# A change to a kernel

A Trainium2 kernel in raw Bass. Each change is traced through the code before it is run; then its result is given, and at the end why.

## The inputs

From the reference program:

~~~python
D_MODEL = 1024
BATCH = 1
SEQ = 512
DEPTH = 2
CHUNK = 64
N_A_LAYERS = DEPTH // 2
N_B_LAYERS = DEPTH - N_A_LAYERS
A_WIDTH = 2 * D_MODEL
A_GROUP_LEN = 128
A_HEAD_CH = 128
A_HEADS = A_WIDTH // A_HEAD_CH
B_HEAD_DIM = 64
B_HEADS = D_MODEL // B_HEAD_DIM
B_WIDTH = B_HEADS * B_HEAD_DIM
B_PREV_CHUNKS = 8
B_BAND = (B_PREV_CHUNKS + 1) * CHUNK
B_LEFT_PAD = B_PREV_CHUNKS * CHUNK
REL_CLIP = 256
N_REL = 2 * REL_CLIP + 1
EPS = 1e-6
NEG_INF = -1e30
DEPTH_2 = 1
HG_HEADS = 8
HG_DIM = 128
HG_WIDTH = HG_HEADS * HG_DIM
HG_CHUNK = 32
MLA_HEADS = 8
QK_NOPE = 128
QK_ROPE = 64
QK_DIM = QK_NOPE + QK_ROPE
V_DIM = 128
Q_LORA = 3 * D_MODEL // 8
KV_LORA = D_MODEL // 4
MLA_WIDTH = MLA_HEADS * V_DIM
Q_BLOCK = 128
ROPE_THETA = 10000.0
N_BRANCH = 2
IN_SPLITS = (HG_WIDTH, HG_WIDTH, HG_WIDTH, HG_WIDTH,
             Q_LORA, KV_LORA, QK_ROPE, MLA_WIDTH,
             N_BRANCH * D_MODEL)
IN_COLS = sum(IN_SPLITS)
_drawn_inputs = setup_inputs
def setup_inputs(seed=0):
    out = dict(first_inputs(seed))
    for name, value in second_inputs(seed + 1).items():
        if name != "x":
            out[name + "_2"] = value
    return out
def setup_inputs(seed=0):
    import zlib
    import numpy as np
    out = dict(_drawn_inputs(seed))
    spreads = {}
    factors = {'a_norm_g': 3.305,
     'a_ln_g': 8.0,
     'a_ln_b': 8.0,
     'kv_norm_g': 8.0,
     'b_norm_g': 8.0,
     'final_norm_g': 2.71,
     'norm_g_2': 5.962,
     'b_gate_2': 8.0,
     'lb_logits_2': 8.0,
     'hg_norm_g_2': 28.646,
     'q_a_g_2': 8.0,
     'kv_a_g_2': 8.0,
     'final_norm_g_2': 7.745}
    for name, (base, spread) in spreads.items():
        noise = np.random.default_rng([zlib.crc32(name.encode()), seed]).standard_normal(out[name].shape)
        drawn = base * np.exp(spread * noise) if base else spread * noise
        out[name] = __import__('jax').numpy.asarray(drawn.astype(out[name].dtype))
    for name, factor in factors.items():
        out[name] = (out[name] * factor).astype(out[name].dtype)
    return out
~~~

## The kernel

This version passes the check below. Parts that the changes do not touch are left out, as marked.

~~~python
from contextlib import ExitStack
import numpy as np
import concourse.bass as bass
from concourse import mybir
F32 = mybir.dt.float32
F32R = mybir.dt.float32r
U32 = mybir.dt.uint32
ALU = mybir.AluOpType
ACT = mybir.ActivationFunctionType
P = 128
S = 512
D = 1024
KT = D // P
TT = S // P
AW = 2048
AH = AW // P
# ... lines 17 to 19 left out
HH = 8
# ... lines 21 to 32 left out
SLAB = 1024
# ... lines 34 to 73 left out
QW = [P * (q + 1) for q in range(TT)]
# ... lines 75 to 83 left out
    def __init__(self, sem, names, rounds=1, prime=0):
        self.sem, self.names, self.rounds, self.prime = sem, list(names), rounds, prime
        self.n, self.next = len(self.names), 0
        assert len(set(self.names)) == self.n
    def did(self, name):
        assert self.names[self.next % self.n] == name, (name, self.names[self.next % self.n])
        self.next += 1
        return self.sem
    def at(self, name, r=0):
        return (r + self.prime) * self.n + (self.names.index(name) + 1)
    def all(self):
        return (self.rounds + self.prime) * self.n
def build(nc, xt, w, vecs, ws, bs, relx, fins, consts, masks_hg, masks_ml, xs, rel_tab, tk, out):
    ctx = ExitStack()
    with ctx:
        def sb(name, shape, dt, where=ctx):
            return where.enter_context(nc.sbuf_tensor(name, shape, dt))
        def sem(name):
            return ctx.enter_context(nc.semaphore(name))
        vec = sb("vec", [P, NVEC], F32)
        cst = sb("cst", [P, 2 * P + 1], F32)
        ident, ones, eps = cst[:, 0:P], cst[:, P:2 * P], cst[:, 2 * P:2 * P + 1]
# ... lines 106 to 108 left out
        raw = sb("raw", [P, 2, SLAB], F32)
        whi = sb("whi", [P, 4, SLAB], F32R)
        wlo = sb("wlo", [P, 4, SLAB], F32R)
        hhi = sb("hhi", [P, KT, S], F32R)
        hlo = sb("hlo", [P, KT, S], F32R)
        with ExitStack() as scope:
            x0 = sb("x0", [P, KT, S], F32, scope)
            mzg = sb("mzg", [P, KT, S], F32, scope)
        yhi = sb("yhi", [P, AH, S], F32R)
# ... lines 118 to 122 left out
        ylo = sb("ylo", [P, AH, S], F32R)
# ... lines 124 to 136 left out
        with ExitStack() as scope:
# ... lines 138 to 140 left out
            diag = sb("diag", [P, 2, S], F32, scope)
# ... lines 142 to 201 left out
        def av_at(q, half, t, side):
            return av[q][:, 4 * half:4 * half + 4, t, BD * side:BD * (side + 1)]
        hv = [u[:, 0:KT, :].rearrange("p h (t v) -> p h t v", v=P) for u in (yhi, ylo)]
# ... lines 205 to 233 left out
        banks = ctx.enter_context(nc.psum_tensor("banks", [P, 8 * S], F32))
        bank = [banks[:, i * S:(i + 1) * S] for i in range(8)]
        mixes = [banks[:, (4 + 2 * q) * S:(6 + 2 * q) * S].rearrange("p (t g v) -> p t g v", t=TT, v=P) for q in range(2)]
        raw_loaded = [sem("raw_loaded0"), sem("raw_loaded1")]
        hi_done = sem("hi_done")
        lo_done = sem("lo_done")
        slab_used = sem("slab_used")
        ld_vec, ld_cst, ld_bs, ld_wt = sem("ld_vec"), sem("ld_cst"), sem("ld_bs"), sem("ld_wt")
        zeros = sem("zeros")
        ld_first, first_hi, first_lo = sem("ld_first"), sem("first_hi"), sem("first_lo")
        ld_x = [sem(f"ld_x0_{p}") for p in range(KT // 2)]
        ld_x1, ld_tab, ld_hm, ld_mm, ld_x3, ld_fin = sem("ld_x1"), [sem("ld_tab0"), sem("ld_tab1")], sem("ld_hm"), sem("ld_mm"), sem("ld_x3"), sem("ld_fin")
        st_x, st_rel, st_out = sem("st_x"), sem("st_rel"), sem("st_out")
        st_t, ld_t = [sem("st_t0"), sem("st_t1")], [sem("ld_t0"), sem("ld_t1")]
        all_steps = []
        def steps(name, names, rounds=1, prime=0):
            s = Steps(sem(name), names, rounds, prime)
            all_steps.append(s)
# ... lines 252 to 254 left out
        proP = steps("pro_pe", ["tok", "wide"])
        proA = steps("pro_act", [f"{n}{t}" for j in range(TT) for n in ("hi", "sq") for t in (2 * j, 2 * j + 1)]
                     + ["exp", "tok", "wide"])
        pieces = [f"{n}{t}" for j in range(TT) for n in ("lo", "acc") for t in (2 * j, 2 * j + 1)]
        pieces.remove("acc0")
        proV = steps("pro_dve", pieces + ["max", "sub0", "sub1", "mean", "inv", "sum", "lbinv", "low", "high", "minus",
                                          "diag"])
# ... lines 262 to 264 left out
        nbP = steps("nb_pe", ["tok", "wide"])
        nbA = steps("nb_act", ["root"] + numbered("hi", 2 * KT))
        nbV = steps("nb_dve", ["mean", "inv", "diag", "full0"]
                    + [name for k in range(1, 2 * KT) for name in (f"full{k}", f"lo{k - 1}")] + [f"lo{2 * KT - 1}"])
        n2P = steps("n2_pe", ["tok", "wide"])
        n2A = steps("n2_act", ["root"] + numbered("hi", KT))
        n2V = steps("n2_dve", ["mean", "inv", "part", "eps", "inv2", "both", "diag", "full0"]
# ... lines 272 to 277 left out
        vaV = steps("va_dve", ["mask", "ones", "aggr", "eps", "inv", "shift"])
        uzP = steps("uz_pe", ["rows", "mix0", "mix1"], 8, prime=1)
        uzA = steps("uz_act", ["vhi", "whi", "u0", "u1", "mixed0", "mixed1", "z0", "z1"], 8, prime=1)
        uzV = steps("uz_dve", ["norm", "vlo", "wlo", "bb"] + [f"{n}{q}" for q in range(2)
                    for n in ("affine", "shift", "gate", "y", "yhi", "ylo")], 8, prime=1)
        w1A = steps("w1_act", ["sq", "hi"], KT)
        w1V = steps("w1_dve", ["x", "acc", "lo"], KT)
        avP = steps("av_pe", numbered("v", TT - 1), 2)
        avA = steps("av_act", numbered("hi", TT), 2)
        avV = steps("av_dve", numbered("lo", TT), 2)
# ... lines 288 to 294 left out
        auV = steps("au_dve", ["plo0", "plo1", "sum1", "sum0", "y", "yhi", "ylo"], PAIRS)
# ... lines 296 to 298 left out
        hvP = steps("hv_pe", numbered("v", TT - 1), 2)
        hvA = steps("hv_act", numbered("hi", TT), 2)
        hvV = steps("hv_dve", numbered("lo", TT), 2)
        hpA = steps("hp_act", ["q", "f", "log", "eb", "en", "ed", "fac", "khi", "kohi", "qhi", "qbhi"], HH)
# ... lines 303 to 312 left out
        dnP = steps("dn_pe", ["tok", "wide"])
        dnA = steps("dn_act", numbered("sq", QL + KL) + ["kp", "root", "wide0", "wide1"] + numbered("hi", QL + KL))
        dnV = steps("dn_dve", ["q1", "q2", "k1"] + ["turn"] + numbered("cross", 4) + ["sum", "mean", "inv", "kplo", "diag"]
# ... lines 316 to 330 left out
        mtV = steps("mt_dve", ["plo", "y", "yhi", "ylo"], MH)
# ... lines 332 to 339 left out
        w3V = steps("w3_dve", ["x0"] + [name for t in range(1, TT) for name in (f"x{t}", f"gain{t - 1}")]
# ... lines 341 to 349 left out
        def sum_bank(u):
            return bank[2] if u < HH - 1 else bank[6]
        def f32(ap):
            return ap.bitcast(F32)
        def parts(slab):
            if slab in RING:
                return whi[:, RING[slab] % 4, :], wlo[:, RING[slab] % 4, :]
            tiles = slice(2 * slab[1], 2 * slab[1] + 2)
            return [u[:, tiles, :].rearrange("p k n -> p (k n)") for u in (yhi, ylo)]
        low_half = [u[:, 0:KT, :].rearrange("p (m j) n -> p m (j n)", j=2) for u in (yhi, ylo)]
        w3_parts = (low_half, (whi, wlo))
        block = ctx.enter_context(nc.Block())
        @block.sync
        def _(sp):
            def table(q, head):
                rows = rel_tab[head, :, :]
                sp.dma_start(tab[:, q, 0:S - BD], rows[:, 0:S - BD]).then_inc(ld_tab[q], 16)
                sp.dma_start(tab[BD:P, q, S - BD:S], rows[BD:P, S - BD:S]).then_inc(ld_tab[q], 16)
            for n in range(NSLAB):
                width = slab_width(n)
                if n == 0:
                    sp.dma_start(x0[:, 0:1, :], xt[:, 0:1, :]).then_inc(ld_x[0], 16)
                    sp.dma_start(raw[:, 0, 0:S], w[0, :, 0:S]).then_inc(ld_first, 16)
                    sp.dma_start(x0[:, 1:2, :], xt[:, 1:2, :]).then_inc(ld_x[0], 16)
                    sp.dma_start(raw[:, 0, S:SLAB], w[0, :, S:SLAB]).then_inc(raw_loaded[0], 16)
                    continue
                if n < TT:
                    sp.dma_start(x0[:, 2 * n:2 * n + 2, :], xt[:, 2 * n:2 * n + 2, :]).then_inc(ld_x[n], 16)
                for q in range(2):
                    if n == AT["av", 2]:
                        sp.wait_ge(st_rel, 16)
                        sp.wait_ge(atM.sem, atM.all())
                        table(q, q)
                    for i in range(PAIRS - 1):
                        if n == AT["az", i] + 7:
                            sp.wait_ge(asV.sem, asV.at(f"max{q}", i))
                            table(q, 2 * i + 2 + q)
                for m in range(KT):
                    if n == AT["pa", m] + 7:
                        sp.wait_ge(mcV.sem, mcV.at("part", m))
                        sp.dma_start(tk[m, :, :], mcg[:, m % 2, :]).then_inc(st_t[m % 2], 16)
                    if m < 2 and n == AT["qk", MH - 1] + 6 + m:
                        sp.wait_ge(slab_used, AT["qk", MH - 1] + 1)
                        sp.wait_ge(st_t[m % 2], 16 * (KT // 2))
                        sp.dma_start(mgt[:, m % 2, :], tk[m, :, :]).then_inc(ld_t[m % 2], 16)
                    if m >= 2 and RING.get(LOADS[n]) == RING["pb", m - 2] + 5:
                        sp.wait_ge(mgV.sem, mgV.at("sum", m - 2))
                        sp.dma_start(mgt[:, m % 2, :], tk[m, :, :]).then_inc(ld_t[m % 2], 16)
                if n >= 2:
                    sp.wait_ge(lo_done, n - 1)
                sp.dma_start(raw[:, n % 2, 0:width], w[n, :, 0:width]).then_inc(raw_loaded[n % 2], 16)
            for t in range(TT):
                sp.wait_ge(w3V.sem, w3V.at(f"high{t}"))
                sp.dma_start(out[t, :, S:D], x[:, TT + t, :]).then_inc(st_out, 16)
            sp.wait_ge(st_out, 32 * TT)
        @block.gpsimd
        def _(pool):
            pool.wait_ge(first_hi, 1)
            nc.gpsimd.tensor_tensor(wlo[:, 0, 0:S], raw[:, 0, 0:S], f32(whi[:, 0, 0:S]), ALU.subtract).then_inc(first_lo, 1)
            for n in range(NSLAB):
                width, begin = slab_width(n), S if n == 0 else 0
                pool.wait_ge(hi_done, n + 1)
                hi, lo = parts(LOADS[n])
                nc.gpsimd.tensor_tensor(lo[:, begin:width], raw[:, n % 2, begin:width], f32(hi[:, begin:width]),
                                        ALU.subtract).then_inc(lo_done, 1)
        @block.tensor
        def _(pe):
            prime(pe, [uzP])
            def mm3(dst, a, b, first, last):
                nc.tensor.matmul(dst, a[0], b[0], start=first, stop=False)
                nc.tensor.matmul(dst, a[1], b[0], start=False, stop=False)
                return nc.tensor.matmul(dst, a[0], b[1], start=False, stop=last)
            def slab(name, i, dst, rhs, first=True, last=True, between=None, tiles=None, offset=0, heads=None,
                     ks=range(KT)):
                hi, lo = parts((name, i))
                pe.wait_ge(lo_done, LD[name, i] + 1)
                for k in ks:
                    if tiles:
                        pe.wait_ge(tiles.sem, tiles.at(f"lo{offset + k}"))
                    if heads:
                        pe.wait_ge(heads.sem, heads.at("ylo", k))
                    a = [t[:, k * P:(k + 1) * P] for t in (hi, lo)]
                    b = [t[:, k, :] for t in rhs]
                    done = mm3(dst[:, :], a, b, first and k == 0, last and k == KT - 1)
                    if k == KT - 1:
                        done.then_inc(slab_used, 1)
# ... lines 436 to 438 left out
            y_lower = (yhi[:, 0:KT, :], ylo[:, 0:KT, :])
            y_upper = (yhi[:, KT:AH, :], ylo[:, KT:AH, :])
            def mean_squares():
                pe.wait_ge(proV.sem, proV.at(f"acc{KT - 1}"))
                pe.wait_ge(ld_cst, 16)
                for t in range(TT):
                    tok = nc.tensor.matmul(bank[7][:, t:t + 1], acc0[:, t * P:(t + 1) * P], ones[:, 0:1], start=True,
                                           stop=True)
                tok.then_inc(proP.did("tok"), 1)
            def token_wide():
                pe.wait_ge(proV.sem, proV.at("diag"))
                pe.wait_ge(vA.sem, vA.at(f"gelu{TT - 1}", 0))
                nc.tensor.matmul(bank[3], ones, r0[:, 1, :], start=True, stop=True).then_inc(proP.did("wide"), 1)
# ... lines 452 to 472 stand in the diff
                            if k == 0 and r == 1 and t == TT - 1:
                                pe.wait_ge(proV.sem, proV.at("mean"))
                            if k == 0 and r == 2 and t == TT - 1:
                                pe.wait_ge(proA.sem, proA.at("wide"))
                            a = [u[:, k, t * P:(t + 1) * P] for u in y_upper]
                            b = [u[:, n % 4, (k % 2) * S:(k % 2 + 1) * S] for u in (whi, wlo)]
                            done = mm3(bank[4 * (r % 2) + t], a, b, k == 0, k == KT - 1)
                    done.then_inc(slab_used, 1)
# ... lines 481 to 485 left out
            for i in range(0, 8):
# ... lines 487 to 495 left out
                pe.wait_ge(uzV.sem, uzV.at("wlo", i))
# ... lines 497 to 500 left out
                for q in range(2):
                    pe.wait_ge(uzV.sem, uzV.at(f"affine{q}", i - 1))
                    cols = slice(q * P, (q + 1) * P)
# ... lines 504 to 515 left out
            for m in range(KT):
                if m == 0:
                    pe.wait_ge(uzV.sem, uzV.at("ylo1", 3))
                if m == 1:
                    pe.wait_ge(uzA.sem, uzA.all())
                if m >= 2:
                    pe.wait_ge(w1V.sem, w1V.at("x", m - 2))
                slab("w1", 2 * m, bank[2 * (m % 2)], y_lower, last=False)
                for k in range(KT):
# ... lines 525 to 556 stand in the diff
                pe.wait_ge(akV.sem, akV.at("qlo", i))
                if i >= 1:
                    pe.wait_ge(auV.sem, auV.at("plo1", i - 1))
                for t in (1, 2, 0, 3):
                    if t == 3 and i >= 1:
                        pe.wait_ge(auV.sem, auV.at("sum1", i - 1))
                    for a, b, first, last in ((qhi, khi, True, False), (qlo, khi, False, False), (qhi, klo, False, True)):
                        for q in range(2):
                            rows, c = slice(BD * q, BD * (q + 1)), AB[q] + AQ[q][t]
                            done = nc.tensor.matmul(banks[:, c:c + QW[t]], a[rows, t * P:(t + 1) * P], b[rows, 0:QW[t]],
                                                    start=first, stop=last)
                            if last and t == 3:
                                done.then_inc(asP.did(f"s{q}"), 1)
# ... lines 570 to 587 left out
            for i in range(PAIRS):
                if i >= 2:
                    pe.wait_ge(auV.sem, auV.at("sum0", i - 2))
                slab("ak", i, bank[0], y_lower, tiles=nbV if i == 0 else None)
# ... lines 592 to 594 left out
                slab("aq", i, bank[1], y_upper, tiles=nbV if i == 0 else None, offset=KT)
                if i == 0:
                    at_values(1)
                    pe.wait_ge(avV.sem, avV.at(f"lo{TT - 1}", 1))
# ... lines 599 to 601 left out
                slab("az", i, bank[1], y_upper)
            done_keys, last_key = range(KT - 1), [KT - 1]
            pe.wait_ge(auV.sem, auV.at("ylo", PAIRS - 2))
            pe.wait_ge(auV.sem, auV.at("sum0", PAIRS - 2))
            slab("w2", 0, bank[0], h, ks=done_keys)
            at_turned(PAIRS - 1)
            pe.wait_ge(asA.sem, asA.at("z", PAIRS - 1))
            slab("w2", 1, bank[1], h, ks=done_keys)
            at_attended(PAIRS - 1)
            slab("w2", 2, bank[3], h, ks=done_keys)
            pe.wait_ge(auV.sem, auV.all())
            for m in range(3):
                slab("w2", m, bank[W2B[m]], h, ks=last_key)
            slab("w2", 3, bank[W2B[3]], h)
            for m in range(4, KT):
                pe.wait_ge(w2V.sem, w2V.at(f"x{m - 4}"))
                slab("w2", m, bank[W2B[m % 4]], h)
            def values(half):
# ... lines 620 to 642 stand in the diff
                    pe.wait_ge(w2V.sem, w2V.all())
                for g, acc in enumerate((nacc, naccb)):
                    tok = nc.tensor.matmul(bank[0][:, g * TT + t:g * TT + t + 1], acc[:, t * P:(t + 1) * P],
                                           ones[:, 0:1], start=True, stop=True)
                if t == TT - 1:
                    tok.then_inc(n2P.did("tok"), 1)
# ... lines 649 to 656 left out
            def hg_diagonal(s, t):
                if t == 0:
                    pe.wait_ge(hpV.sem, hpV.at("qlo", s))
                    if s >= 1:
                        pe.wait_ge(htV.sem, htV.at("diag", s - 1))
                cols = slice(t * P, (t + 1) * P)
                last = mm3(bank[5][:, cols], [u[:, cols] for u in hks], [u[:, t, 0:P] for u in hqxs], True, True)
                if t == TT - 1:
                    last.then_inc(htP.did("diag"), 1)
            def hg_cross(s, t):
# ... lines 667 to 671 left out
                cols = slice(t * P, (t + 1) * P)
                last = mm3(banks[:, 6 * S + t * 2 * P:6 * S + t * 2 * P + CROSS], [u[:, cols] for u in hkos],
# ... lines 674 to 676 left out
            def hg_square(u):
                pe.wait_ge(hoV.sem, hoV.at("sqlo", u))
                if u < HH - 1:
                    pe.wait_ge(htA.sem, htA.at("z", u + 1))
                else:
                    pe.wait_ge(htV.sem, htV.at("far", u))
                nc.tensor.matmul(sum_bank(u), hones[:, :], hsqhi[:, :], start=True, stop=False)
                nc.tensor.matmul(sum_bank(u), hones[:, :], hsqlo[:, :], start=False, stop=True).then_inc(hoP.did("ms"), 1)
# ... lines 685 to 694 left out
            def hg_updates(s, k):
                if k == 1 and s >= 1:
                    hg_square(s - 1)
# ... lines 698 to 724 left out
            for r in range(HH):
# ... lines 726 to 732 left out
                if r == 1:
                    pe.wait_ge(hvV.sem, hvV.all())
# ... lines 735 to 743 left out
                if r == 0:
                    pe.wait_ge(n2V.sem, n2V.all())
# ... lines 746 to 765 left out
            def ml_project(r):
                n = AT["qk", r]
                pe.wait_ge(lo_done, n + 1)
# ... lines 769 to 807 left out
            def ml_values(p):
                n = AT["uv", p]
                pe.wait_ge(lo_done, n + 1)
# ... lines 811 to 837 left out
            pe.wait_ge(dnV.sem, dnV.at("diag"))
            for g, b in enumerate((6, 3)):
                wide = nc.tensor.matmul(bank[b], ones, ddiag[:, g, :], start=True, stop=True)
            wide.then_inc(dnP.did("wide"), 1)
# ... lines 842 to 885 left out
            for m in range(KT):
                if m >= 2:
                    pe.wait_ge(mgV.sem, mgV.at("b", m - 2))
                slab("pb", m, bank[m % 2], y_upper, heads=mtV if m == 0 else None)
# ... lines 890 to 896 left out
            def out_group(at, ks=range(KT)):
                g, t = GROUPS[at]
                pe.wait_ge(lo_done, max(LD["w3", TT * g + c] for c in range(TT)) + 1)
                rows = slice(t * P, (t + 1) * P)
                for k in ks:
                    if at == 0:
                        pe.wait_ge(mgV.sem, mgV.at("lo", k))
                    last = mm3(bank[W3B[at]], (mgh[:, k, rows], mgl[:, k, rows]),
                               [u[:, :, k * P:(k + 1) * P] for u in w3_parts[g]], k == 0, k == KT - 1)
                if KT - 1 in ks:
# ... lines 907 to 916 left out
        def _(act):
# ... lines 918 to 922 left out
            def cut():
# ... lines 924 to 929 left out
                if slab in KEPT:
                    act.wait_ge(slab_used, AT["pa", KT - 1] + 1)
                elif RING[slab] >= 4:
                    act.wait_ge(slab_used, AT[FREED[RING[slab] - 4]] + 1)
                begin = S if n == 0 else 0
# ... lines 935 to 942 stand in the diff
                    cut()
                for t in (2 * j, 2 * j + 1):
                    act.wait_ge(ld_x[j], 32 if t == 1 else 16)
                    if t == 1:
# ... lines 947 to 952 stand in the diff
                    nc.scalar.activation(sq0[:, t % 2, :], x0[:, t, :], ACT.Square).then_inc(proA.did(f"sq{t}"), 1)
            act.wait_ge(proV.sem, proV.at("sub1"))
            nc.scalar.activation(lb[:, 1:3, :], lb[:, 1:3, :], ACT.Exp).then_inc(proA.did("exp"), 1)
            for r in range(4):
                for j in range(4):
                    if r or j:
                        cut()
                    if r == 1 and j == 1:
                        act.wait_ge(proP.sem, proP.at("wide"))
                        nc.scalar.activation(r0[:, 0, :], bank[3], ACT.Copy).then_inc(proA.did("wide"), 1)
                    k = 4 * r + j - 6
                    if 0 <= k < KT:
                        act.wait_ge(n0[2].sem, n0[2].at(f"full{k}"))
                        nc.scalar.activation(hhi[:, k, :], full0[:, k % 3, :], ACT.Copy).then_inc(n0[1].did(f"hi{k}"), 1)
                if r == 0:
                    act.wait_ge(proV.sem, proV.at("inv"))
                    nc.scalar.activation(rtok[:, 2, :], rtok[:, 1, :], ACT.Sqrt).then_inc(proA.did("tok"), 1)
                    act.wait_ge(proA.sem, proA.at("tok"))
# ... lines 971 to 984 left out
            for i in range(0, 8):
# ... lines 986 to 988 left out
                nc.scalar.activation(vhi[:, :, :], vraw[:, :, bass.ds(i * 2 * P, 2 * P)],
                                     ACT.Copy).then_inc(uzA.did("vhi"), 1)
                act.wait_ge(ld_wt, 32 * i + 32)
                nc.scalar.activation(wts[:, :, 0, :], wt[:, :, :], ACT.Copy).then_inc(uzA.did("whi"), 1)
# ... lines 993 to 995 left out
                act.wait_ge(uzV.sem, uzV.at("wlo", i))
# ... lines 997 to 1001 left out
                for q in range(2):
                    act.wait_ge(uzP.sem, uzP.at(f"mix{q}", i))
                    act.wait_ge(uzV.sem, uzV.at(f"ylo{q}", i - 1))
                    nc.scalar.activation(mt[:, q, :].rearrange("p (t v) -> p t v", v=P), mixes[q][:, :, 1, :], ACT.Copy,
# ... lines 1006 to 1011 left out
            act.dma_start(x[:, :, :], xt).then_inc(ld_x1, 16)
            for m in range(KT):
                cut()
                cut()
                act.wait_ge(w1V.sem, w1V.at("x", m))
                if m >= 2:
                    act.wait_ge(w1V.sem, w1V.at("acc", m - 2))
                nc.scalar.activation(nsq[:, m % 2, :], x[:, m, :], ACT.Square).then_inc(w1A.did("sq"), 1)
                nc.scalar.activation(hhi[:, m, :], x[:, m, :], ACT.Copy, scale=col("kv_g", m)).then_inc(w1A.did("hi"), 1)
            def at_values(half):
                for t in range(TT):
                    if t < TT - 1:
                        act.wait_ge(avP.sem, avP.at(f"v{t}", half))
# ... lines 1025 to 1031 left out
            def keys(i):
# ... lines 1033 to 1035 left out
                nc.scalar.activation(khi[:, :], bank[0], ACT.Copy).then_inc(akA.did("khi"), 1)
            def queries(i):
                used("aq", i)
                nc.scalar.activation(qhi[:, :], bank[1], ACT.Copy, scale=BD ** -0.5).then_inc(akA.did("qhi"), 1)
            def turned(i):
                for q in range(2):
                    act.wait_ge(auP.sem, auP.at(f"t{q}", i))
                    nc.scalar.activation(phi[:, q, :], banks[:, AB[q]:AB[q] + SW], ACT.Copy).then_inc(auA.did(f"phi{q}"), 1)
            def lower_terms(i):
                for q in (1, 0):
# ... lines 1046 to 1049 left out
                    nc.scalar.activation(ao[to, :], bank[AO[i][q]][of, :], ACT.Copy).then_inc(auA.did(f"low{q}"), 1)
# ... lines 1051 to 1064 left out
            act.wait_ge(nbV.sem, nbV.at("inv"))
            nc.scalar.activation(rt1[:, 2, :], rt1[:, 1, :], ACT.Sqrt).then_inc(nbA.did("root"), 1)
            cut()
            for k in range(2 * KT):
# ... lines 1069 to 1072 left out
                act.wait_ge(nbV.sem, nbV.at(f"full{k}"))
                to = yhi[:, k, :]
                nc.scalar.activation(to, nfull[:, k % 3, :], ACT.Copy).then_inc(nbA.did(f"hi{k}"), 1)
# ... lines 1076 to 1106 left out
            def hg_values(half):
                for t in range(TT):
                    if t < TT - 1:
                        act.wait_ge(hvP.sem, hvP.at(f"v{t}", half))
# ... lines 1111 to 1118 left out
            act.wait_ge(n2V.sem, n2V.at("both"))
            nc.scalar.activation(rt2[:, 6:8, :], rt2[:, 4:6, :], ACT.Sqrt).then_inc(n2A.did("root"), 1)
            cut()
            for k in range(KT):
                act.wait_ge(n2V.sem, n2V.at(f"full{k}"))
                nc.scalar.activation(hhi[:, k, :], nfull[:, k % 3, :], ACT.Copy).then_inc(n2A.did(f"hi{k}"), 1)
# ... lines 1125 to 1127 left out
            act.wait_ge(n2V.sem, n2V.all())
            def hg_square(u):
                if u >= 1:
                    act.wait_ge(hoV.sem, hoV.at("ylo", u - 1))
                act.wait_ge(htP.sem, htP.at("o", u))
                nc.scalar.activation(ho[:, 0, :], bank[3], ACT.Square).then_inc(hoA.did("sq"), 1)
                act.wait_ge(hoA.sem, hoA.at("sq", u))
                act.wait_ge(hpV.sem, hpV.at("k", min(u + 1, HH - 1)))
                nc.scalar.activation(hsqhi[:, :], ho[:, 0, :], ACT.Copy).then_inc(hoA.did("sqhi"), 1)
# ... lines 1137 to 1149 left out
            def hg_keys(s):
# ... lines 1151 to 1153 left out
                nc.scalar.activation(hkts[0][:, :, :], bank[4][:, 0:3 * P].rearrange("p (t d) -> p t d", d=P),
                                     ACT.Copy).then_inc(htA.did("kthi"), 1)
# ... lines 1156 to 1264 left out
                    act.wait_ge(mgV.sem, mgV.at("lo", m - 2))
# ... lines 1266 to 1275 left out
            act.wait_ge(dnP.sem, dnP.at("wide"))
# ... lines 1277 to 1351 left out
        def _(dve):
# ... lines 1353 to 1406 left out
            dve.wait_ge(proA.sem, proA.at("wide"))
# ... lines 1408 to 1420 left out
            V.tensor_copy(rones[:, :], ones).then_inc(vaV.did("ones"), 1)
# ... lines 1422 to 1433 left out
            for i in range(0, 8):
# ... lines 1435 to 1443 left out
                dve.wait_ge(uzA.sem, uzA.at("whi", i))
                V.tensor_tensor(wts[:, :, 1, :], wt[:, :, :], f32(wts[:, :, 0, :]), ALU.subtract).then_inc(uzV.did("wlo"), 1)
# ... lines 1446 to 1453 left out
                for q in range(2):
# ... lines 1455 to 1469 left out
                    V.tensor_copy(yh, mt[:, q:q + 1, :]).then_inc(uzV.did(f"yhi{q}"), 1)
                    dve.wait_ge(uzV.sem, uzV.at(f"yhi{q}", i))
                    V.tensor_tensor(ylo[:, bass.ds(2 * i + q, 1), :], mt[:, q:q + 1, :], f32(yh),
                                    ALU.subtract).then_inc(uzV.did(f"ylo{q}"), 1)
# ... lines 1474 to 1478 left out
            for m in range(KT):
                used("w1", 2 * m + 1)
                V.tensor_tensor(x[:, m, :], x[:, m, :], bank[2 * (m % 2)], ALU.add).then_inc(w1V.did("x"), 1)
                dve.wait_ge(w1A.sem, w1A.at("sq", m))
                if m == 0:
                    V.tensor_copy(nacc[:, :], nsq[:, 0, :]).then_inc(w1V.did("acc"), 1)
                else:
                    dve.wait_ge(w1V.sem, w1V.at("acc", m - 1))
                    V.tensor_tensor(nacc[:, :], nacc[:, :], nsq[:, m % 2, :], ALU.add).then_inc(w1V.did("acc"), 1)
                dve.wait_ge(w1A.sem, w1A.at("hi", m))
                V.scalar_tensor_tensor(hlo[:, m, :], x[:, m, :], cols("kv_g", KT)[m], f32(hhi[:, m, :]), ALU.mult,
                                       ALU.subtract).then_inc(w1V.did("lo"), 1)
            dve.wait_ge(nbP.sem, nbP.at("tok"))
            V.tensor_scalar(rt1[:, 0, :], bank[1][:, 0:TT], 1.0 / D, EPS, ALU.mult, ALU.add).then_inc(nbV.did("mean"), 1)
            dve.wait_ge(nbV.sem, nbV.at("mean"))
            V.reciprocal(rt1[:, 1, :], rt1[:, 0, :]).then_inc(nbV.did("inv"), 1)
            dve.wait_ge(nbA.sem, nbA.at("root"))
            V.tensor_tensor(adiag.rearrange("p (t n) -> p t n", n=P), ident.unsqueeze(1).to_broadcast([P, TT, P]),
                            rt1[:, 2, :].unsqueeze(2).to_broadcast([P, TT, P]), ALU.mult).then_inc(nbV.did("diag"), 1)
            dve.wait_ge(nbP.sem, nbP.at("wide"))
            gains = cols("kv_g", KT) + cols("b_g", KT)
            for k in range(2 * KT + 1):
                if k < 2 * KT:
                    if k >= 3:
                        dve.wait_ge(nbV.sem, nbV.at(f"lo{k - 3}"))
                    V.scalar_tensor_tensor(nfull[:, k % 3, :], x[:, k % KT, :], gains[k], bank[3], ALU.mult,
                                           ALU.mult).then_inc(nbV.did(f"full{k}"), 1)
                if k >= 1:
                    dve.wait_ge(nbA.sem, nbA.at(f"hi{k - 1}"))
                    V.tensor_tensor(ylo[:, k - 1, :], nfull[:, (k - 1) % 3, :], f32(yhi[:, k - 1, :]),
                                    ALU.subtract).then_inc(nbV.did(f"lo{k - 1}"), 1)
            def at_values(half):
                for t in range(TT):
                    dve.wait_ge(avA.sem, avA.at(f"hi{t}", half))
                    for q in range(2):
                        got = bank[4 + t].rearrange("p (h v) -> p h v", v=P)[:, :, BD * q:BD * (q + 1)]
                        hi, to = f32(av_at(q, half, t, q)), av_at(q, half, t, 1 - q)
                        if half == 0:
                            lo = V.scalar_tensor_tensor(to, got, rt1[:, 2, t:t + 1], hi, ALU.mult, ALU.subtract)
                        else:
                            lo = V.tensor_tensor(to, got, hi, ALU.subtract)
                    lo.then_inc(avV.did(f"lo{t}"), 1)
# ... lines 1521 to 1537 left out
            def gated(i):
# ... lines 1539 to 1542 left out
                V.tensor_copy(hhi[:, i, :], ay[:, :]).then_inc(auV.did("yhi"), 1)
                dve.wait_ge(auV.sem, auV.at("yhi", i))
                V.tensor_tensor(hlo[:, i, :], ay[:, :], f32(hhi[:, i, :]), ALU.subtract).then_inc(auV.did("ylo"), 1)
# ... lines 1546 to 1586 left out
            for m in range(KT):
# ... lines 1588 to 1590 left out
                V.scalar_tensor_tensor(ylo[:, KT + m, :], x[:, m, :], g12[:, m:m + 1], f32(yhi[:, KT + m, :]), ALU.mult,
# ... lines 1592 to 1599 left out
            dve.wait_ge(n2P.sem, n2P.at("tok"))
            V.tensor_scalar(rt2[:, 0, :], bank[0][:, 0:TT], 1.0 / D, EPS, ALU.mult, ALU.add).then_inc(n2V.did("mean"), 1)
            dve.wait_ge(n2V.sem, n2V.at("mean"))
            V.reciprocal(rt2[:, 5, :], rt2[:, 0, :]).then_inc(n2V.did("inv"), 1)
            dve.wait_ge(n2V.sem, n2V.at("inv"))
            V.scalar_tensor_tensor(rt2[:, 1, :], bank[0][:, TT:2 * TT], 1.0 / D, rt2[:, 5, :], ALU.mult,
                                   ALU.mult).then_inc(n2V.did("part"), 1)
            dve.wait_ge(n2V.sem, n2V.at("part"))
            V.tensor_scalar(rt2[:, 2, :], rt2[:, 1, :], 1.0, EPS, ALU.mult, ALU.add).then_inc(n2V.did("eps"), 1)
            dve.wait_ge(n2V.sem, n2V.at("eps"))
            V.reciprocal(rt2[:, 3, :], rt2[:, 2, :]).then_inc(n2V.did("inv2"), 1)
            dve.wait_ge(n2V.sem, n2V.at("inv2"))
            V.tensor_tensor(rt2[:, 4, :], rt2[:, 3, :], rt2[:, 5, :], ALU.mult).then_inc(n2V.did("both"), 1)
            dve.wait_ge(n2A.sem, n2A.at("root"))
            V.tensor_tensor(diag[:, 0, :].rearrange("p (t n) -> p t n", n=P), ident.unsqueeze(1).to_broadcast([P, TT, P]),
                            rt2[:, 6, :].unsqueeze(2).to_broadcast([P, TT, P]), ALU.mult).then_inc(n2V.did("diag"), 1)
            dve.wait_ge(n2P.sem, n2P.at("wide"))
            for k in range(KT + 1):
                if k < KT:
                    if k >= 3:
                        dve.wait_ge(n2V.sem, n2V.at(f"lo{k - 3}"))
                    V.scalar_tensor_tensor(nfull[:, k % 3, :], x[:, k, :], g12[:, k:k + 1], bank[3], ALU.mult,
                                           ALU.mult).then_inc(n2V.did(f"full{k}"), 1)
                if k >= 1:
                    dve.wait_ge(n2A.sem, n2A.at(f"hi{k - 1}"))
                    V.tensor_tensor(hlo[:, k - 1, :], nfull[:, (k - 1) % 3, :], f32(hhi[:, k - 1, :]),
                                    ALU.subtract).then_inc(n2V.did(f"lo{k - 1}"), 1)
            def hg_values(half):
                for t in range(TT):
                    dve.wait_ge(hvA.sem, hvA.at(f"hi{t}", half))
                    heads = slice(4 * half, 4 * half + 4)
                    V.scalar_tensor_tensor(hv[1][:, heads, t, :], bank[4 + t].rearrange("p (h v) -> p h v", v=P),
                                           rt2[:, 6, t:t + 1], f32(hv[0][:, heads, t, :]), ALU.mult,
                                           ALU.subtract).then_inc(hvV.did(f"lo{t}"), 1)
            hg_values(0)
            def blocks(ap):
                return ap.rearrange("p (b t) -> p b t", t=P)
            def chunks(ap):
                return ap.rearrange("p (b c i) -> p b c i", c=HB, i=HC)
            def spread(ap, shape):
                return ap.to_broadcast([P, *shape])
# ... lines 1641 to 1652 stand in the diff
                V.tensor_copy(yhi[:, u, :], ho[:, 0, :]).then_inc(hoV.did("yhi"), 1)
                dve.wait_ge(hoV.sem, hoV.at("yhi", u))
                V.tensor_tensor(ylo[:, u, :], ho[:, 0, :], f32(yhi[:, u, :]), ALU.subtract).then_inc(hoV.did("ylo"), 1)
            def hg_stage(s):
                dve.wait_ge(htA.sem, htA.at("kthi", s))
                V.tensor_tensor(hkts[1][:, :, :], bank[4][:, 0:3 * P].rearrange("p (t d) -> p t d", d=P),
                                f32(hkts[0][:, :, :]), ALU.subtract).then_inc(htV.did("ktlo"), 1)
                dve.wait_ge(htP.sem, htP.at("diag", s))
                hs3, mask = blocks(hs[:, :]), hm[:, S:S + P + CROSS].bitcast(U32).unsqueeze(1)
                V.copy_predicated(hs3, spread(mask[:, :, 0:P], (TT, P)), blocks(bank[5])).then_inc(htV.did("diag"), 1)
                dve.wait_ge(htP.sem, htP.at("cross", s))
                cross = banks[:, 6 * S:8 * S].rearrange("p (b t) -> p b t", t=2 * P)
                for before, name, c, at in (("diag", "near", 1, 0), ("near", "mid", 2, 3 * HC), ("mid", "far", 3, 5 * HC)):
# ... lines 1666 to 1669 left out
                dve.wait_ge(htA.sem, htA.at("shi", s))
                V.tensor_tensor(hss[1][:, :], hs[:, :], f32(hss[0][:, :]), ALU.subtract).then_inc(htV.did("slo"), 1)
                dve.wait_ge(htP.sem, htP.at("u", s))
                V.tensor_copy(hst[:, 0, :], bank[4][:, 0:P]).then_inc(htV.did("st1"), 1)
                for n in (1, 2):
                    dve.wait_ge(htV.sem, htV.at(f"st{n}", s))
# ... lines 1676 to 1685 stand in the diff
                                ALU.add).then_inc(hpV.did("k"), 1)
                dve.wait_ge(hpA.sem, hpA.at("log", r))
                V.tensor_tensor_scan(hb[:, :], hm[:, 0:S], hf[:, :], 0.0, ALU.mult, ALU.add).then_inc(hpV.did("b"), 1)
                dve.wait_ge(hpV.sem, hpV.at("b", r))
                b3 = hb[:, :].rearrange("p (n c) -> p n c", c=HC)
# ... lines 1691 to 1737 left out
            V.tensor_copy(hones[:, :], ones).then_inc(hzV.did("ones"), 1)
            dve.wait_ge(ld_hm, 16)
            dve.wait_ge(hzV.sem, hzV.all())
            for r in range(HH):
                if r >= 2:
                    hg_square(r - 2)
                if r >= 1:
                    hg_stage(r - 1)
                hg_project(r)
                if r == 0:
# ... lines 1748 to 1753 stand in the diff
                for j in range(4):
                    to, of = slice(32 * j, 32 * (j + 1)), slice(32 * (j ^ 1), 32 * (j ^ 1) + 32)
                    V.tensor_tensor(mt1[to, 1, :], src[of, :], mm[of, 2, :], ALU.mult).then_inc(steps_.did(f"cross{j}"), 1)
                dve.wait_ge(steps_.sem, steps_.at("cross3", r))
                V.tensor_tensor(mt1[:, 0, :], mt1[:, 0, :], mt1[:, 1, :], ALU.add).then_inc(steps_.did("sum"), 1)
# ... lines 1759 to 1770 left out
            def ml_output(s):
# ... lines 1772 to 1775 left out
                V.tensor_copy(yhi[:, KT + s, :], mt1[:, 1, :]).then_inc(mtV.did("yhi"), 1)
                dve.wait_ge(mtV.sem, mtV.at("yhi", s))
                V.tensor_tensor(ylo[:, KT + s, :], mt1[:, 1, :], f32(yhi[:, KT + s, :]),
                                ALU.subtract).then_inc(mtV.did("ylo"), 1)
# ... lines 1780 to 1796 left out
            V.tensor_tensor(ddiag[:, :, :].rearrange("p g (t n) -> p (g t) n", n=P),
                            ident.unsqueeze(1).to_broadcast([P, 2 * TT, P]),
                            rt3[:, 2, :, :].rearrange("p g t -> p (g t)").unsqueeze(2).to_broadcast([P, 2 * TT, P]),
                            ALU.mult).then_inc(dnV.did("diag"), 1)
            gains = cols("qa_g", QL) + cols("kva_g", KL)
            for t in range(QL + KL + 1):
                if t < QL + KL:
                    dve.wait_ge(dnA.sem, dnA.at(f"wide{t // QL}"))
# ... lines 1805 to 1811 left out
            for r in range(MH):
# ... lines 1813 to 1817 left out
                if even:
                    dve.wait_ge(mrP.sem, mrP.at("rope", p))
                    if r >= 2:
                        dve.wait_ge(mtV.sem, mtV.at("ylo", r - 2))
# ... lines 1822 to 1878 left out
                dve.wait_ge(mhA.sem, mhA.at("hi", m))
                V.tensor_tensor(mgl[:, m, :], mcg[:, m % 2, :], f32(mgh[:, m, :]), ALU.subtract).then_inc(mgV.did("lo"), 1)
# ... lines 1881 to 1922 left out
    hq, hf, hi, hz, cq, ckv, kr, mz, gl = np.split(wi, cuts, axis=1)
# ... lines 1924 to 1986 left out
~~~

## The check

Each version is built for the chip and then run in the instruction-level simulator with its race detector on. The run must end, and the outputs must be finite and agree with the reference within bounds. A version can fail by a data race, a semaphore race, a deadlock, NaN or inf, wrong values, a read of memory that it has not written, or a refusal by the build. The simulator fills memory that was never written with NaN and refuses most reads of bytes that still belong to an earlier tile. The race detector takes semaphore waits and drains, with what follows from them, as order. Queue order serves between TensorE's matmuls and transposes, except in the row-tile case below; on another engine it does not order a compute instruction's write after an earlier compute instruction's read, whatever the distance. It also counts as data races, when nothing orders them, two engines on one PSUM bank and 32-partition quadrant, reads included; two matmuls from different row tiles of one tiling mode into one bank and quadrant; and two Pool instructions in which different Q7 cores both read or both write the same 16 partitions, the cores being counted from each operand's start partition. A wait on an engine's compute instruction covers its earlier compute instructions. Most reads of SBUF or PSUM bytes last written under another tensor's name are refused, padding included.

## Change 1, to the kernel above

~~~diff
--- before.py
+++ after.py
@@ -452,21 +452,33 @@
             def zero_product():
                 nc.tensor.matmul(bank[6], hhi[:, 0, 0:P], hhi[:, 0, :], start=True, stop=True)
             pe.wait_ge(zeros, 1)
-            for n in range(10):
+            for n in range(11):
                 zero_product()
-            pe.wait_ge(first_hi, 1)
-            for n in range(5):
-                zero_product()
+            def first_values(k):
+                slot, x_part = k // 2, (yhi, ylo)
+                w_cols = slice((k % 2) * S, (k % 2 + 1) * S)
+                for a, b in ((0, 0), (1, 0), (0, 1)):
+                    if (a, b) == (0, 0):
+                        pe.wait_ge(proA.sem, proA.at(f"hi{k}"))
+                        pe.wait_ge(*((first_hi, 1) if k == 0 else (hi_done, slot + 1)))
+                    elif a:
+                        pe.wait_ge(proV.sem, proV.at(f"lo{k}"))
+                    else:
+                        pe.wait_ge(*((first_lo, 1) if k == 0 else (lo_done, slot + 1)))
+                    for t in range(TT):
+                        done = nc.tensor.matmul(bank[t], x_part[a][:, KT + k, t * P:(t + 1) * P],
+                                                (whi, wlo)[b][:, slot, w_cols], start=k == 0 and (a, b) == (0, 0),
+                                                stop=k == KT - 1 and b == 1)
+                return done
             for r in range(4):
                 for j in range(4):
                     n = AT["v", 4 * r + j]
-                    if r or j:
+                    if r:
                         pe.wait_ge(lo_done, n + 1)
                     for k in (2 * j, 2 * j + 1):
-                        if r == 0 and j == 0:
-                            pe.wait_ge(*((first_lo, 1) if k == 0 else (lo_done, 1)))
                         if r == 0:
-                            pe.wait_ge(proV.sem, proV.at(f"lo{k}"))
+                            done = first_values(k)
+                            continue
                         for t in range(TT):
                             if k == 0 and r >= 2:
                                 pe.wait_ge(vA.sem, vA.at(f"gelu{t}", r - 2))
@@ -525,32 +537,37 @@
                     if m == 0:
                         pe.wait_ge(uzV.sem, uzV.at(f"ylo{k % 2}", 4 + k // 2))
                     slab("w1", 2 * m + 1, bank[2 * (m % 2)], y_upper, first=False, ks=[k])
+            def slab_pairs(j):
+                ks = (2 * j, 2 * j + 1)
+                if j < 3:
+                    return [(k, t) for k in ks for t in range(TT)]
+                return [(k, t) for t in range(TT) for k in ks]
             def at_values(half):
                 for j in range(4):
                     n = AT["av", 4 * half + j]
                     pe.wait_ge(lo_done, n + 1)
-                    for k in (2 * j, 2 * j + 1):
-                        if half == 0:
-                            pe.wait_ge(w1V.sem, w1V.at("lo", k))
-                        else:
-                            pe.wait_ge(nbV.sem, nbV.at(f"lo{k}"))
-                        for t in range(TT):
-                            if half == 1 and k == 0:
-                                pe.wait_ge(avV.sem, avV.at(f"lo{t}", 0))
-                            a = [u[:, k, t * P:(t + 1) * P] for u in (h, y_lower)[half]]
-                            b = [u[:, n % 4, (k % 2) * S:(k % 2 + 1) * S] for u in (whi, wlo)]
-                            done = mm3(bank[4 + t], a, b, k == 0, k == KT - 1)
-                            if k == KT - 1 and t < TT - 1:
-                                done.then_inc(avP.did(f"v{t}"), 1)
-                        if k == KT - 1 or k == 2 * j + 1:
+                    for k, t in slab_pairs(j):
+                        if t == 0:
+                            if half == 0:
+                                pe.wait_ge(w1V.sem, w1V.at("lo", k))
+                            else:
+                                pe.wait_ge(nbV.sem, nbV.at(f"lo{k}"))
+                        if half == 1 and k == 0:
+                            pe.wait_ge(avV.sem, avV.at(f"lo{t}", 0))
+                        a = [u[:, k, t * P:(t + 1) * P] for u in (h, y_lower)[half]]
+                        b = [u[:, n % 4, (k % 2) * S:(k % 2 + 1) * S] for u in (whi, wlo)]
+                        done = mm3(bank[4 + t], a, b, k == 0, k == KT - 1)
+                        if k == KT - 1 and t < TT - 1:
+                            done.then_inc(avP.did(f"v{t}"), 1)
+                        if k == 2 * j + 1 and t == TT - 1:
                             done.then_inc(slab_used, 1)
-                        if half == 0 and k == 0:
+                        if half == 0 and k == 0 and t == TT - 1:
                             pe.wait_ge(w1V.sem, w1V.at("acc", KT - 1))
                             for t in range(TT):
                                 tok = nc.tensor.matmul(bank[1][:, t:t + 1], nacc[:, t * P:(t + 1) * P], ones[:, 0:1],
                                                        start=True, stop=True)
                             tok.then_inc(nbP.did("tok"), 1)
-                        if half == 0 and k == 1:
+                        if half == 0 and k == 1 and t == TT - 1:
                             pe.wait_ge(nbV.sem, nbV.at("diag"))
                             nc.tensor.matmul(bank[3], ones, adiag, start=True, stop=True).then_inc(nbP.did("wide"), 1)
             def at_scores(i):
@@ -620,23 +637,22 @@
                 for j in range(4):
                     n = AT["hv", 4 * half + j]
                     pe.wait_ge(lo_done, n + 1)
-                    for k in (2 * j, 2 * j + 1):
-                        if half == 0:
+                    for k, t in slab_pairs(j):
+                        if half == 0 and t == 0:
                             pe.wait_ge(w2V.sem, w2V.at(f"lo{k}"))
-                        for t in range(TT):
-                            if half == 1 and k == 0:
-                                pe.wait_ge(hvV.sem, hvV.at(f"lo{t}", 0))
-                            a = [u[:, k, t * P:(t + 1) * P] for u in y_upper]
-                            b = [u[:, n % 4, (k % 2) * S:(k % 2 + 1) * S] for u in (whi, wlo)]
-                            done = mm3(bank[4 + t], a, b, k == 0, k == KT - 1)
-                            if half == 0 and 1 <= TT * (k - 4) + t <= TT:
-                                token_sums(TT * (k - 4) + t - 1)
-                            if half == 0 and k == KT - 2 and t == 0:
-                                pe.wait_ge(n2V.sem, n2V.at("diag"))
-                                nc.tensor.matmul(bank[3], ones, diag[:, 0, :], start=True,
-                                                 stop=True).then_inc(n2P.did("wide"), 1)
-                            if k == KT - 1 and t < TT - 1:
-                                done.then_inc(hvP.did(f"v{t}"), 1)
+                        if half == 1 and k == 0:
+                            pe.wait_ge(hvV.sem, hvV.at(f"lo{t}", 0))
+                        a = [u[:, k, t * P:(t + 1) * P] for u in y_upper]
+                        b = [u[:, n % 4, (k % 2) * S:(k % 2 + 1) * S] for u in (whi, wlo)]
+                        done = mm3(bank[4 + t], a, b, k == 0, k == KT - 1)
+                        if half == 0 and 1 <= TT * (k - 4) + t <= TT:
+                            token_sums(TT * (k - 4) + t - 1)
+                        if half == 0 and k == KT - 2 and t == 0:
+                            pe.wait_ge(n2V.sem, n2V.at("diag"))
+                            nc.tensor.matmul(bank[3], ones, diag[:, 0, :], start=True,
+                                             stop=True).then_inc(n2P.did("wide"), 1)
+                        if k == KT - 1 and t < TT - 1:
+                            done.then_inc(hvP.did(f"v{t}"), 1)
                     done.then_inc(slab_used, 1)
             def token_sums(t):
                 if t == 0:
@@ -935,8 +951,6 @@
                 nc.scalar.activation(parts(slab)[0][:, begin:width], raw[:, n % 2, begin:width], ACT.Copy).then_inc(hi_done, 1)
             def used(name, i):
                 act.wait_ge(slab_used, AT[name, i] + 1)
-            act.wait_ge(ld_first, 16)
-            nc.scalar.activation(whi[:, 0, 0:S], raw[:, 0, 0:S], ACT.Copy).then_inc(first_hi, 1)
             act.wait_ge(ld_vec, 16)
             for j in range(TT):
                 if j:
@@ -947,6 +961,9 @@
                         cut()
                     nc.scalar.activation(yhi[:, KT + t, :], x0[:, t, :], ACT.Copy,
                                          scale=col("a_g", t)).then_inc(proA.did(f"hi{t}"), 1)
+                    if t == 0:
+                        act.wait_ge(ld_first, 16)
+                        nc.scalar.activation(whi[:, 0, 0:S], raw[:, 0, 0:S], ACT.Copy).then_inc(first_hi, 1)
                 for t in (2 * j, 2 * j + 1):
                     if t >= 2:
                         act.wait_ge(proV.sem, proV.at(f"acc{max(t - 2, 1)}"))
@@ -1641,12 +1658,11 @@
             def hg_square(u):
                 dve.wait_ge(hoA.sem, hoA.at("sqhi", u))
                 V.tensor_tensor(hsqlo[:, :], ho[:, 0, :], f32(hsqhi[:, :]), ALU.subtract).then_inc(hoV.did("sqlo"), 1)
-            def hg_finish(u):
-                if u == HH - 1:
-                    hg_square(u)
+            def hg_norm(u):
                 dve.wait_ge(hoA.sem, hoA.at("root", u))
                 V.scalar_tensor_tensor(ho[:, 0, :], bank[3], cols("hg_g", 1)[0], ho[:, 1, :], ALU.mult,
                                        ALU.mult).then_inc(hoV.did("norm"), 1)
+            def hg_finish(u):
                 dve.wait_ge(hoV.sem, hoV.at("norm", u))
                 V.tensor_tensor(ho[:, 0, :], ho[:, 0, :], hz[:, u % 2, :], ALU.mult).then_inc(hoV.did("y"), 1)
                 dve.wait_ge(hoV.sem, hoV.at("y", u))
@@ -1676,10 +1692,12 @@
                     V.scalar_tensor_tensor(hst[:, n, :], hst[:, n - 1, :], hfac[:, n, 7:8], bank[4][:, n * P:(n + 1) * P],
                                            ALU.mult, ALU.add).then_inc(htV.did(f"st{n + 1}"), 1)
                 if s >= 1:
-                    hg_finish(s - 1)
+                    hg_norm(s - 1)
                 dve.wait_ge(htA.sem, htA.at("sthi", s))
                 V.tensor_tensor(hsts[1][:, :, :], hst[:, :, :], f32(hsts[0][:, :, :]),
                                 ALU.subtract).then_inc(htV.did("stlo"), 1)
+                if s >= 1:
+                    hg_finish(s - 1)
             def hg_project(r):
                 dve.wait_ge(hpA.sem, hpA.at("f", r))
                 V.tensor_scalar(hk[:, :], he[:, :], lbn[:, r:r + 1], lb[:, 3, r:r + 1], ALU.mult,
@@ -1748,6 +1766,8 @@
                     hg_values(1)
             hg_square(HH - 2)
             hg_stage(HH - 1)
+            hg_square(HH - 1)
+            hg_norm(HH - 1)
             hg_finish(HH - 1)
             def rotate(steps_, src, r=0):
                 V.tensor_tensor(mt1[:, 0, :], src, mm[:, 1, :], ALU.mult).then_inc(steps_.did("turn"), 1)
~~~

### Trace

1. The diff, hunk by hunk.
- Hunk 1 (PE): 11 warm-up products into `bank[6]` instead of 10 + 5, and the wait on `first_hi` is dropped there. New `first_values(k)` writes `bank[0..3]` from `yhi`/`ylo` tile `KT + k` and `whi`/`wlo` slot `k // 2`. It waits on `proA`, `proV`, `first_hi`, `first_lo`, `hi_done`, `lo_done`.
- Hunk 2 (PE `at_values`): `slab_pairs(3)` runs t outer, k inner; banks 4..7, 1, 3; `avP`, `nbP`, `slab_used`.
- Hunk 3 (PE `values`): the same order; `hvP`, `n2P`, `token_sums`.
- Hunks 4 and 5 (ACT): the copy into `whi[:, 0, 0:S]` (`ld_first`, `first_hi`) moves behind `hi0`.
- Hunks 6 to 8 (DVE): `hg_finish` splits into `hg_norm` and `hg_finish`; `stlo` now lies between them; the tail for `HH - 1` is written out.

2. Accumulation in `first_values`. At k = 0, pair (0,0) sets `start` on t = 0..3, one bank each. The Trainium skill, PSUM, states that a first matmul clears the written bits of its own bank only, so the four groups do not disturb each other. Pairs (1,0) and (0,1) add lo·hi and hi·lo, the terms of `mm3`. `stop` falls on k = 7, b = 1. Operands keep the old shapes, [128,128] and [128,512].

3. Waits in `first_values`.
- k = 0: `hi0` covers `yhi[:, 8]`, `first_hi` covers `whi[:, 0, 0:512]`, `lo0` covers `ylo[:, 8]`, `first_lo` covers `wlo[:, 0, 0:512]`.
- k = 1: slot 0, columns 512:1024, `hi_done >= 1` and `lo_done >= 1`; both producers use `begin = S` for slab 0.
- k = 4: slot 2, `hi_done >= 3`, `lo_done >= 3`. k = 7: slot 3, both at 4.
The old code took slot `n % 4` and waited `lo_done >= n + 1` with `n = AT["v", j]`. `AT` is left out, but the old j = 0 case waits `(lo_done, 1)` and the SP loop loads `w[0]` into `raw[:, 0]`, so n is 0 for j = 0 and likely n = j = `k // 2`. Is `hi_done` safe for a second waiter? Only ACT's `cut` increments it in the printed lines, one per slab, and Pool already waits on the same values. Each read has its own wait.

4. What does `continue` skip at r = 0? The inner t loop, whose waits are guarded by `r >= 2`, `r == 1`, `r == 2`; none applies. `done.then_inc(slab_used, 1)` stands at the j level and takes the returned matmul, the last reader of the slot. The Trainium skill, TensorE: Matmul & The Clock Gate, states that matmuls start and end in program order, so that increment covers the earlier ones. The count stays 4 for r = 0.

5. Can the new ACT order close a cycle? ACT runs: wait `ld_vec`, wait `ld_x[0] >= 16`, `hi0`, wait `ld_first`, copy to `whi`, wait `ld_x[0] >= 32`, `cut()`, `hi1`. All three loads are issued by SP at n = 0 with no wait before them. Pool waits `first_hi`, then `hi_done >= 1`. PE at k = 0 needs `hi0`, `first_hi`, `lo0`, `first_lo`; none of them needs PE. `cut()` for slabs 0..3 has `RING < 4` and waits on no `slab_used`. The `ld_x[0]` waits are unchanged. The moved copy has no `proA.did`, so the name order holds. Does SP overwrite `raw[:, 0]` early? Slab 2 waits `lo_done >= 1`, which follows `hi_done >= 1`, an ACT increment later than the moved copy. The dropped `first_hi` wait guarded products that read only `hhi`, covered by `zeros`.

6. `at_values`, j = 0..2: the order is (k, 0..3), as before, and the blocks once placed after the t loop now fire at `t == TT - 1`. The inner `for t in range(TT)` rebinds t and leaves it at 3; the next test needs `k == 1`, and the outer loop rebinds t. No effect. For j = 3 the order is (6,0), (7,0), (6,1), (7,1), (6,2), (7,2), (6,3), (7,3). The waits `lo6` and `lo7` fall at t = 0, before the first use of each tile. `v0`, `v1`, `v2` fire at (7,0), (7,1), (7,2), in name order. `slab_used` fires at (7,3), once per j, as the old condition gave.

7. `v0` now arrives while k = 6 is still unread for t = 1..3. Does a consumer write what PE still reads? Each t has its own bank, so ACT on `bank[4]` and PE on `bank[5]` do not meet. In the old order PE was still reading tile 7 and slab slot `n % 4` after `v0`; the new exposure is tile 6 only. Consumers write `av_at(...)`; `av` is left out. PE reads `h` in half 0, `y_lower` in half 1, and `y_lower` is read later by `slab("ak", i, ..., y_lower)`; `av` aside, `hhi`/`hlo` tile 6 is next written by `gated(6)`, far later. No printed write hits tile 6.

8. `values`: PE reads `y_upper`, tiles 8..15; consumers write `hv`, which is `u[:, 0:KT, :]`, tiles 0..7. Disjoint. `token_sums` fires where `4(k-4)+t` is 1..4: (4,1), (4,2), (4,3), (5,0), all in j = 2, order unchanged. `wide` stays at (6,0), and `diag` depends on `tok` from (5,0). `w2V` `lo7` at (7,0) was already implied by `w2V.all()` in `token_sums(0)`. The final `done` is (7,3).

9. DVE split. `hoV` names keep their order: `sqlo`, `norm`, `y`, `yhi`, `ylo`; `htV` order is untouched. `norm` moves nowhere relative to `st3`; `stlo(s)` moves ahead of `y`, `yhi`, `ylo` of s − 1. `stlo` touches `hst` and `hsts`; the finish touches `ho`, `hz`, `yhi`, `ylo`. `hg_finish` keeps its wait on `norm`.

10. Two risks remain from that move. First, a cycle: DVE now waits `sthi(s)` before `ylo(s-1)`. The printed ACT wait on `ylo(u-1)` opens `hg_square(u)`, which also needs PE's `o(u)`; ACT would stall only if `hg_square(s)` preceded `sthi(s)`. The ACT order is left out. Second, lost cover: a wait on `stlo(s)` used to imply the finish of s − 1. `bank[3]` is read by `norm`, still ahead of `stlo`. `ho[:, 0]` has the explicit `ylo` wait. The overwrite of `yhi[:, s-1]`, which is `hv`, still follows the wait on `root`. The read of `hz[:, (s-1) % 2]` must precede ACT's write for head s + 1; that wait is left out. No printed line shows it lost.

11. Tail: old sequence for u = 7 was square, norm, y, yhi, ylo; the new three calls give the same. Inside `hg_stage(7)` the calls use u = 6.

12. Weighing. Counts of `slab_used`, `avP`, `hvP`, `hoV` are unchanged, the arithmetic differs only in summation order, and no space is added. The riskiest new access is PE reading `whi[:, slot]` before the low part exists, closed by `pe.wait_ge(*((first_hi, 1) if k == 0 else (hi_done, slot + 1)))`. The open points, `hz` and the ACT order around `sthi`, lie in lines left out. The forecast is a pass, with a data race as the likeliest alternative.

Verdict before the run: it passes the check (chance of passing: 77 in 100).

### Result

The version failed with a semaphore race.

~~~text
SemaphoreRace: Activation (I-8077) waits for semaphore $113 ld_x0_0 >= 16, which can be met by SP (I-52) (incremented it to 16) and also by SP (I-54) (incremented it to 32): on hardware the wait may pass after either.
~~~

## Trying a fix

The message sets the ACT wait `ld_x[0] >= 16` (I-8077, `$113`) against two SP loads that raise `ld_x0_0`: I-52, tile 0 of `x0`, to 16, and I-54, tile 1, to 32. SP issues both without a wait, with the `ld_first` load between them. Their increments can mix, so 16 need not mean that tile 0 has landed. Before the change, ACT waited on `ld_first` first; that load follows tile 0 in SP's queue and likely settled its count. Hunks 4 and 5 moved that wait behind `hi0`, so step 5's "unchanged" waits lost their cover. Tile 0 needs a count of its own. Moving the `ld_first` wait back would tie `hi0` to the weights again; a separate semaphore keeps the new order. The printed waits on the other `ld_x` semaphores have one load each.

~~~diff
--- before.py
+++ after.py
@@ -242,4 +242,5 @@
         zeros = sem("zeros")
         ld_first, first_hi, first_lo = sem("ld_first"), sem("first_hi"), sem("first_lo")
+        ld_tile0 = sem("ld_tile0")
         ld_x = [sem(f"ld_x0_{p}") for p in range(KT // 2)]
         ld_x1, ld_tab, ld_hm, ld_mm, ld_x3, ld_fin = sem("ld_x1"), [sem("ld_tab0"), sem("ld_tab1")], sem("ld_hm"), sem("ld_mm"), sem("ld_x3"), sem("ld_fin")
@@ -369,5 +370,5 @@
                 width = slab_width(n)
                 if n == 0:
-                    sp.dma_start(x0[:, 0:1, :], xt[:, 0:1, :]).then_inc(ld_x[0], 16)
+                    sp.dma_start(x0[:, 0:1, :], xt[:, 0:1, :]).then_inc(ld_tile0, 16)
                     sp.dma_start(raw[:, 0, 0:S], w[0, :, 0:S]).then_inc(ld_first, 16)
                     sp.dma_start(x0[:, 1:2, :], xt[:, 1:2, :]).then_inc(ld_x[0], 16)
@@ -957,5 +958,5 @@
                     cut()
                 for t in (2 * j, 2 * j + 1):
-                    act.wait_ge(ld_x[j], 32 if t == 1 else 16)
+                    act.wait_ge(ld_tile0 if t == 0 else ld_x[j], 16)
                     if t == 1:
                         cut()
~~~

`ld_tile0` and `ld_x[0]` now each receive one load of 16, and each ACT wait asks for that full count, so no other increment can meet it. One semaphore is added, likely within the 256 on the core, of which some are reserved. A left-out wait for 32 on `ld_x[0]` would deadlock, though `hi0` and `hi1` likely cover other readers. The left-out ACT order around `sthi` and the `hz` reuse could still hide a second fault. A pass is more likely than not. Chance of passing: 76 in 100.

The patched version passed the check.

The run confirms the repair in the simulator; the patched version was not run on a chip. The patch cures the fault: `ld_tile0` and `ld_x[0]` carry one load each, and ACT waits for the full 16. It takes one more semaphore and gives up no part of the change. Of the two `ld_x[0]` waits of step 5, only the wait for 16 had lost its cover: the wait for 32 asked for the whole count of both loads and still followed the wait on `ld_first`. The forecast guessed at left-out waits: none for 32 on `ld_x[0]` deadlocked the run, and no fault around `sthi` or `hz` showed.

## Why change 1 failed

A wait for at least a DMA count, where no earlier wait of the engine already covers that count, tolerates an uncounted increment only if it is ordered after the wait or after the counted increments; tile 1's load is ordered after neither. The Trainium skill, DMA: Bandwidth & Descriptors, states that a shared count can fill from the later load's early engines, so on a chip `hi0` can copy a stale tile 0. It also says a load's semaphore write lands after earlier writes of the same engine, so the old `ld_first` wait covered tile 0 if both loads used the same engines. That wait is likely what the checker had accepted; moving it back alone was not run.

The trace in hindsight. Step 5 went wrong: "The `ld_x[0]` waits are unchanged." It listed the new ACT order correctly, with `ld_x[0] >= 16` ahead of `ld_first`, but asked only about cycles, the name order, an early overwrite of `raw[:, 0]` and the dropped `first_hi` wait. It assumed that an unchanged line keeps its cover and did not ask which increments can meet 16. Step 12 therefore named the wrong riskiest access. Its "the arithmetic differs only in summation order" is also wrong, without harm: each bank still receives its terms in the old order. The open points of steps 10 and 12 (`hz`, `sthi`) are untouched by the repair, and the patched version passes the simulator.

To carry over. When a wait on a DMA semaphore is moved later or removed, recheck each wait that used to follow it on that engine: count the loads in flight on its semaphore, and distrust any wait for less than their total, unless each increment that it does not count is ordered after that wait or after the increments that it counts.
